# A change to a kernel

A Trainium2 kernel in raw Bass. Each change is traced through the code before it is run; then its result is given, and at the end why.

## The inputs

From the reference program:

~~~python
D_MODEL = 1024
BATCH = 1
SEQ = 256
DEPTH = 2
CTX_LEN = 256
GRID_W = 64
N_MIXERS = 2
N_HEADS = 16
N_KV_HEADS = 4
HEAD_DIM = D_MODEL // N_HEADS
KV_GROUP = N_HEADS // N_KV_HEADS
ROPE_PAIRS_PER_AXIS = HEAD_DIM // 4
ROPE_THETA = 10000.0
Q_BLOCK = 128
CONV_WIDTH = 31
CONV_PAD = CONV_WIDTH // 2
D_FF = (((8 * D_MODEL + 2) // 3 + 255) // 256) * 256
N_CONV_LAYERS = (DEPTH + N_MIXERS - 1) // N_MIXERS
N_ATTN_LAYERS = DEPTH // N_MIXERS
N_MOD = 6
EPS = 1e-6
HEAD_DIM_2 = 64
ROPE_DIMS = HEAD_DIM_2 // 4
ROPE_THETA_2 = 500000.0
CONV_W = 3
CONV_WIDTH_2 = 512
DIFF_HEADS = 4
DIFF_V_DIM = 2 * HEAD_DIM_2
NSA_HEADS = 8
NSA_GROUPS = 2
NSA_HPG = NSA_HEADS // NSA_GROUPS
CMP_BLOCK = 32
CMP_STRIDE = 16
SEL_BLOCK = 64
SEL_TOPK = 16
N_LOCAL_SEL = 2
WINDOW = 512
PHI_HIDDEN = 128
BRANCH_WIDTH = 512
N_BRANCHES = 3
D_FF_2 = 2816
ALPHA = (2 * DEPTH) ** 0.25
BETA = (8 * DEPTH) ** -0.25
LN_EPS = 1e-5
NEG = -1e30
BIG = 1e30
D_IN = sum(COL_SIZES)
def setup_inputs(seed=0):
    out = dict(first_inputs(seed))
    for name, value in second_inputs(seed + 1).items():
        if name != "x":
            out[name + "_2"] = value
    return out
def setup_inputs(seed=0):
    import zlib
    import numpy as np
    out = dict(_drawn_inputs(seed))
    spreads = {}
    factors = {'conv_b_pw1': 8.0,
     'conv_b_dw': 7.356,
     'conv_ln_b': 8.0,
     'conv_b_pw2': 6.771,
     'attn_q_g': 8.0,
     'attn_k_g': 8.0,
     'diff_subln_2': 8.0,
     'nsa_cmp_pos_2': 7.119,
     'ffn_conv_b_2': 6.073}
    for name, (base, spread) in spreads.items():
        noise = np.random.default_rng([zlib.crc32(name.encode()), seed]).standard_normal(out[name].shape)
        drawn = base * np.exp(spread * noise) if base else spread * noise
        out[name] = __import__('jax').numpy.asarray(drawn.astype(out[name].dtype))
    for name, factor in factors.items():
        out[name] = (out[name] * factor).astype(out[name].dtype)
    return out
~~~

## The kernel

This version passes the check below. Parts that the changes do not touch are left out, as marked.

~~~python
import numpy as np
from contextlib import ExitStack
import concourse.bass as bass
from concourse import mybir
F32 = mybir.dt.float32
F32R = mybir.dt.float32r
ACT = mybir.ActivationFunctionType
ALU = mybir.AluOpType
AX = mybir.AxisListType.X
D = 1024
T = 256
FT = 22
PIECE = 1024
# ... lines 14 to 16 left out
AHEAD = NPIECE - 1
NEXT = NPIECE
ALPHA = 4 ** 0.25
HD = 64
SC = HD ** -0.5
# ... lines 22 to 28 stand in the diff
FFN1 = [11, 11]
FIRST = 4
MODS = {"S0": (0, 2, 2), "S1": (1, 2, 2), "C": (4, 4, 1), "N": (8, 2, 1), "F": (10, 3, 1), "A": (13, 3, 1),
        "T0": (16, 4, 1), "T1": (20, 2, 1), "G": (22, 2, 1)}
MOST = 4
# ... lines 34 to 38 left out
def stream_blocks():
# ... lines 40 to 43 left out
    def run(tiles, first, k0=0, kt=8, then=()):
        group(tiles[:first], k0, kt)
        mod(*then)
        for t in tiles[first:]:
            group([t], k0, kt)
    def cols(name, idx, c0, n, width):
        b.extend(("w", name, idx, k * 128, c0, n, width) for k in range(8))
    def mod(*names):
        for name in names:
            for g in mod_groups(name):
                b.extend(("raw", "w_mod", (g // 12,), k * 128, g % 12 * 512, 512, 512) for k in range(8))
    def ffn(up, down, l, parts, then=()):
        j0 = 0
        for n in parts:
            run([(name, (l,), c0 + j * 128) for j in range(j0, j0 + n) for name, c0 in up], FIRST, then=() if j0 else then)
            run([(down, (l,), m * 128) for m in range(8)], FIRST, j0, n)
            j0 += n
    w13 = (("ffn_w1", 0), ("ffn_w3", 0))
    pw1 = [("conv_w_pw1", (0,), (o + j) * 128) for j in range(8) for o in (8, 0)]
    mod("S0")
    group(pw1[:FIRST], 0, 4)
    mod("S1")
# ... lines 66 to 73 stand in the diff
    mod("A")
    run([("attn_wq", (0,), m * 128) for m in range(8)], 1)
    mod("T0", "T1")
    run([("attn_wo", (0,), m * 128) for m in range(8)], FIRST)
    ffn(w13, "ffn_w2", 1, FFN1, ["G"])
    for l in range(2):
        def z(*tiles, first=1):
# ... lines 81 to 100 left out
    out, at = [], 0
# ... lines 102 to 109 left out
    off, at = {}, 0
# ... lines 111 to 125 left out
    off, at = {}, 0
# ... lines 127 to 136 left out
    def sig(self, name, *points):
        if name not in self.sems:
            self.sems[name] = self.make(name)
        self.value[name] = self.value.get(name, 0) + 1
        for p in points:
            assert not self.final or self.point[p] == (name, self.value[name]), p
            assert self.final or p not in self.point, p
            self.point[p] = (name, self.value[name])
        return self.sems[name]
    def on(self, *point):
        if not self.final:
            return None, 0
        name, v = self.point[point]
        return self.sems[name], v
# ... lines 151 to 154 left out
        self.e, self.got = e, {}
    def wait_ge(self, s, v):
        if s is not None and v > self.got.get(id(s), 0):
            self.e.wait_ge(s, v)
            self.got[id(s)] = v
# ... lines 160 to 165 left out
class Slots:
    def __init__(self, ev):
        self.ev, self.bufs, self.turn, self.held, self.until, self.before = ev, {}, {}, {}, {}, {}
    def place(self, stage, name, kind, ids, aps):
        self.bufs[stage, name] = (kind, ids, aps)
        self.turn[stage, name] = 0
# ... lines 172 to 188 left out
    def at(self, key):
        if key not in self.until:
            return next(iter(self.until.values()))[1]
        return self.until[key][1]
def build(nc, wstream, vecs_d, const_d, xin, out):
# ... lines 194 to 204 left out
    blocks = [(at // PIECE, at % PIECE, blk[6], at % PIECE + blk[6] == PIECE, blk[0]) for at, blk in plan]
    ctx = ExitStack()
    with ctx:
        def sb(name, shape, dt=F32):
            return ctx.enter_context(nc.sbuf_tensor(name, shape, dt))
# ... lines 210 to 215 left out
        Y = sb("Y", [128, 4096])
# ... lines 217 to 219 left out
        MA = sb("MA", [128, 2, 4, 2, 8])
# ... lines 221 to 223 left out
        tmpb = sb("tmpb", [128, NTMP, 512])
        rtb = sb("rtb", [128, 2, T])
        def overlay(*specs):
            held = [nc.sbuf_tensor(name, shape, dt) for name, shape, dt in specs]
            got = [h.__enter__() for h in held]
# ... lines 229 to 235 stand in the diff
                       (f"NQ{l}", [128, 4, T], F32), (f"KD{l}", [128, 2, 2, T], F32), (f"VD{l}", [128, 2, 2, 2, 64], F32),
                       (f"YCh{l}", [128, 4, T], F32R), (f"YCl{l}", [128, 4, T], F32R)) for l in range(2)]
        FH = [overlay((f"fh{l}", [128, 16, T], F32R), (f"fl{l}", [128, 16, T], F32R)) for l in range(2)]
        banks = [ctx.enter_context(nc.psum_tensor(f"pb{i}", [128, 512], F32)) for i in range(8)]
        ev = Events(lambda name: ctx.enter_context(nc.semaphore(name)))
        sig, on, now = ev.sig, ev.on, ev.now
# ... lines 242 to 247 left out
        slots = Slots(ev)
        slots.place(0, "pm", "bank", [2, 3, 4, 1, 0], [banks[i][:, :] for i in (2, 3, 4, 1, 0)])
        slots.place(0, "pt", "bank", range(5, 7), [b[:, :] for b in banks[5:7]])
        slots.place(0, "pst", "bank", [7], [banks[7][:, :]])
        slots.place(0, "root", "root", range(3), [SM[:, 218 + 8 * i:226 + 8 * i] for i in range(3)])
        slots.place(0, "small", "small", range(8), [SM[:, 16 + 12 * i:28 + 12 * i] for i in range(8)])
        slots.place(-2, "pm", "bank", range(0, 5), [b[:, :] for b in banks[0:5]])
        slots.place(-2, "pt", "bank", range(5, 7), [b[:, :] for b in banks[5:7]])
        slots.place(-2, "pst", "bank", [7], [banks[7][:, :]])
# ... lines 257 to 269 stand in the diff
        scratch(1.3, sq=[1, 2, 3, 0], accb=[5], accc=[6], xz=[7, 4], s=[8, 9, 10])
        scratch(1.4, row=[0], root=[8, 9], rt=[1, 2, 3, 10], mt=[4, 5, 6, 7])
        scratch(2, hr=[1, 2, 3, 4, 7, 8], hq=[9, 10], wide=[5, 6])
        scratch(3, row=[0], p=[5, 6, 7, 8, 9, 10])
        scratch(4, row=[0], sq=[1, 2, 3], acc=[4], t=[5, 6, 7], s=[8, 9, 10])
        for l in range(2):
            scratch(9 + 10 * l, r=[2, 3, 4, 5, 6, 7, 8, 9, 10])
# ... lines 277 to 284 left out
        def con(name, a=0, b=None, p0=0, p1=128):
            n = dict(CONSTS)[name]
            return CON[p0:p1, coff[name] + a:coff[name] + (n if b is None else b)]
        def vec(name, i=0, n=1):
            return VEC[:, voff[name] + i:voff[name] + i + n]
# ... lines 290 to 305 left out
        def two(ap):
            return ap.rearrange("p (s t) -> p s t", s=2)
# ... lines 308 to 327 left out
        tile_turn, turn_tag = {}, {}
# ... lines 329 to 333 left out
        def on_pool(s):
            tag = turn_tag.get(s, "")
            if s in [tile_turn[key] + 5 for key in (("wo2", 0, 7), ("wo2", 1, 7), ("down2", 0, 1, 7))]:
                return True
            if tag == "wo" and s <= tile_turn["q", 7] + 5:
                return False
            if tag in ("wo", "wo2", "down2"):
                return True
            if tag == "pw1":
# ... lines 343 to 348 stand in the diff
                return s % 3 == 2
            return False
        def sync(e):
            w = Seen(e)
            def load(dst, src, s):
# ... lines 354 to 374 left out
        def tensor(e):
# ... lines 376 to 379 left out
            part = [-2]
            def block(kind):
                raw_ = kind == "raw"
                p, o, width, last, got = queue[raw_][at[raw_]]
# ... lines 384 to 386 left out
            def bank(ring, key, *until):
                for u in slots.take(part[0], ring, key, *until):
                    w.wait_ge(*u)
                return slots.at(key)
# ... lines 391 to 394 left out
            def lin_first(keys, kt, src, n, high, low, until=None, between=lambda k: None, idle=0):
                got = [bank("pm", ("lin",) + key, *(until(key) if until else [("ev",) + key])) for key in keys]
                warm(got[0], idle)
                for k in range(kt):
                    xh, xl = src(k)
# ... lines 400 to 415 left out
                    for ti, key in enumerate(keys):
                        p, last, hi = held[ti]
                        i = e.matmul(got[ti][:, 0:n], hi, xl, start=False, stop=k == kt - 1)
                        points = ([("wdone", p)] if last else []) + ([("lin",) + key] if k == kt - 1 else [])
# ... lines 420 to 422 left out
            def lin(keys, kt, src, n, xon, until=None, between=lambda k: None, idle=0):
                got = [bank("pm", ("lin",) + key, *(until(key) if until else [("ev",) + key])) for key in keys]
                warm(got[0], idle)
                for k in range(kt):
                    for ti, key in enumerate(keys):
# ... lines 428 to 432 left out
                        xh, xl = src(k)
# ... lines 434 to 440 left out
                        points = ([("wdone", p)] if last else []) + ([("lin",) + key] if k == kt - 1 else [])
# ... lines 442 to 448 left out
            def lin_tok(key, kind, n, tiles, src, xon, until):
                got = [bank("pm", ("lin", key, s), *until(s)) for s in range(tiles)]
                for k in range(8):
# ... lines 452 to 455 left out
                    xh, xl = src(k)
# ... lines 457 to 459 left out
                    for s in range(tiles):
# ... lines 461 to 464 left out
                        points = ([("wdone", p)] if last and s == tiles - 1 else []) + ([("lin", key, s)] if k == 7 else [])
                        if points:
                            i.then_inc(sig("pe_lin", *points), 1)
            def mod_half(name, m, half):
# ... lines 469 to 481 left out
                for c in range(4):
# ... lines 483 to 485 left out
                    if c % 2:
                        points = [("wdone", p)] + ([("modmm", name)] if last and c == 3 else [])
# ... lines 488 to 490 left out
            def feed(*names):
                pend.extend((name, m, half) for name in names for m in range(MODS[name][1]) for half in range(2))
            def bite(n):
                for name, m, half in pend[:n]:
                    mod_half(name, m, half)
                del pend[:n]
# ... lines 497 to 508 left out
            def sums(key, tile, b, n, start, stop, point, mat="mean", parts=1):
# ... lines 510 to 514 left out
            def quarters(S, tile, n, start, stop, point):
                b = slots.at(("stat", S))
                for c in range(4):
                    i = e.matmul(b[32 * c:32 * c + 32, 0:n // 4], con("mean", 0, 32), tile[:, c * n // 4:(c + 1) * n // 4],
                                 start=start, stop=stop)
                i.then_inc(sig("pe_stat", point), 1)
# ... lines 521 to 553 left out
            def acc_sums(S, n, until=None):
# ... lines 555 to 558 left out
                w.wait_ge(*on("sq", S, 7))
# ... lines 560 to 581 left out
            def x_sums(R, n, own=range(8)):
                bank("pst", ("stat", R), ("root", R))
                for k in range(8):
                    w.wait_ge(*on("sq", R, k))
# ... lines 586 to 601 left out
            def second(k):
                if k == 0:
                    bite(2)
                if k == 1:
                    bite(1)
                if k == 2:
                    mod_tr()
# ... lines 609 to 649 stand in the diff
                    bank("norm", ("stat", "cz"), ("rec", "cvm"))
# ... lines 651 to 668 stand in the diff
                lin([("pw2", m)], 8, H2, 512, hx("cn"))
            feed("F")
            sums3("y0", "r0", lambda: bite(1))
            widen("y0", 512, ("rdone", "r0", 7), idle=2)
            widen("r0", 512, ("mt", "n1", 7))
# ... lines 674 to 702 left out
            def head_sums(key, n):
                b = bank("pst", ("stat", key), ("root", key))
                w.wait_ge(*on("sq", key))
# ... lines 706 to 740 left out
            def a_scores(n0):
# ... lines 742 to 748 left out
                for t in range(3):
                    for n in (n0, n0 + 1):
                        rows = slice(64 * (n % 2), 64 * (n % 2) + 64)
# ... lines 752 to 802 left out
            for l in range(2):
# ... lines 804 to 814 left out
                def early(i):
# ... lines 816 to 819 left out
                    elif what[0] == "hidden":
                        b = bank("pst", ("hidrow", l), ("hidcopy", l))
                        for kv in range(2):
                            kb3 = slots.at(("kb", l, kv)).rearrange("p (l m) -> p l m", l=16)
                            w.wait_ge(*on("kbp", l, kv))
                            for half in range(2):
# ... lines 826 to 828 left out
                                for k in range(8):
                                    c = k % 4
                                    i_ = e.matmul(b[32 * c:32 * c + 32, 128 * kv:128 * kv + 128], kb3[:, half * 8 + k, :],
# ... lines 832 to 837 left out
                def hidden_sum():
# ... lines 839 to 841 left out
                    for kv in range(2):
                        i_ = e.matmul(b[:, 30 * kv:30 * kv + 30], t[:, 128 * kv:128 * kv + 128], con("blocks", 0, 30),
                                      start=True, stop=True)
                    i_.then_inc(sig("pe_cmp", ("hid", l)), 1)
                def hidden_w2():
# ... lines 847 to 850 left out
                    for g in range(2):
                        i_ = e.matmul(b[0:15, 64 + g * 64:128 + g * 64], gl[:, 30 + g * 15:45 + g * 15],
# ... lines 853 to 950 left out
                def n_values(hp):
# ... lines 952 to 959 left out
                    for br in range(2):
                        for h, y in halves:
                            e.matmul(y, VD[:, 0, br, h // 4, :], two(slots.at(("nT", l, h, br)))[:, 0, :], start=False, stop=False)
                        for h, y in halves:
                            i_ = e.matmul(y[:, 128:T], VD[:, 1, br, h // 4, :], two(slots.at(("nT", l, h, br)))[:, 1, 128:T],
# ... lines 965 to 996 left out
                def centered(F, keys, kt, src, xh, xo):
# ... lines 998 to 1003 left out
                    def token_sums(bk, o, t, start, stop, point):
                        for c in range(4):
                            i_ = e.matmul(bk[32 * c:32 * c + 32, o:o + T // 4], con("mean", 0, 32),
# ... lines 1007 to 1042 left out
        def scalar(e):
            w = Seen(e)
            nxt = [0]
            rows = []
            def hi_to(key, ahead=None):
                for s in range(nxt[0], reach(key, ahead) + 1):
                    p = split_of[s]
                    w.wait_ge(*landed(p))
                    if s >= NPIECE:
                        w.wait_ge(*on("wdone", split_of[s - NPIECE]))
                    e.activation(whi[:, s % NPIECE, :], raw[:, p % NRAW, :], ACT.Copy).then_inc(sig("act_hi", ("hi", p)), 1)
                    nxt[0] = s + 1
            def buf(stage, ring, key, *until):
                for u in slots.take(stage, ring, key, *until):
                    w.wait_ge(*u)
                return slots.at(key)
# ... lines 1059 to 1077 left out
            def acc_square(stage, S, k, src, shape=lambda t: t, last=7):
# ... lines 1079 to 1082 left out
                e.activation(shape(t), src, ACT.Square).then_inc(sig("act_sq", ("sq", S, k)), 1)
            def z_square(stage, S, k, slot):
# ... lines 1085 to 1090 left out
                for s in range(2):
                    i = e.activation(t[:, s * T:(s + 1) * T], Y[:, k * 512 + s * T:k * 512 + (s + 1) * T], ACT.Square,
                                     scale=MA[:, 0, slot, s, k:k + 1])
                i.then_inc(sig("act_sq", ("sq", key, k)), 1)
            def root_y(stage, S, R):
                t = buf(stage, "root", ("root", S), ("spread", S), ("root", R))
                w.wait_ge(*con_in)
                w.wait_ge(*on("sums", S + "c"))
                e.activation(t[:, 0:128], slots.at(("stat", S))[:, 0:128], ACT.Sqrt, bias=con("eps6")).then_inc(
                    sig("act_root", ("root", S)), 1)
            def root_x(stage, S, R):
                t = buf(stage, "root", ("root", R), ("spread", R))
                w.wait_ge(*on("mean2", R))
                e.activation(t[:, 0:128], slots.at(("root", S))[:, 128:256], ACT.Sqrt, bias=con("eps6")).then_inc(
                    sig("act_root", ("root", R)), 1)
            def x_square(R, k, n):
# ... lines 1107 to 1109 left out
                e.activation(two(t) if n == 512 else t[:, 0:T], src, ACT.Square).then_inc(sig("act_sq", ("sq", R, k)), 1)
            def modulated(S, l, shift, segs, k):
                t = slots.at(("mt", S, k))
                w.wait_ge(*on("mod", l, 2 * shift + k // 4))
                w.wait_ge(*on("mt", S, k))
                for s in range(segs):
                    i = e.activation(Hh[:, k * 512 + s * T:k * 512 + (s + 1) * T], t[:, s * T:(s + 1) * T], ACT.Identity,
                                     bias=mvec(l, shift, s, k))
# ... lines 1118 to 1120 left out
            e.activation(csz[:, :, 2 * MOST - 2:2 * MOST], vec("c", 0, 16).rearrange("p (s k) -> p k s", s=2), ACT.Silu).then_inc(
# ... lines 1122 to 1127 left out
            e.activation(XM[:, :], slots.at(("stat", "x0"))[:, 0:128], ACT.Copy).then_inc(sig("act_root", ("xm",)), 1)
# ... lines 1129 to 1131 left out
            for k in range(8):
                modulated("n0", 0, 0, 2, k)
                if k == 0:
                    hi_to(("pw1", 0), -2)
                if k == 3:
                    row(1, "S1")
                    hi_to(("pw1", 0), -1)
# ... lines 1139 to 1168 stand in the diff
            w.wait_ge(*on("sums", "cv"))
            e.activation(t[:, 256:384], slots.at(("stat", "cz"))[:, 0:128], ACT.Square).then_inc(sig("act_root", ("cm2",)), 1)
            w.wait_ge(*on("cvar"))
            e.activation(t[:, 0:128], t[:, 0:128], ACT.Sqrt, bias=con("eps6")).then_inc(sig("act_root", ("root", "cv")), 1)
            preload(ACT.Silu)
            for k in range(8):
                t = slots.at(("ct", k))
                w.wait_ge(*on("ct", k))
                e.activation(t, t, ACT.Silu, bias=vec("conv_ln_b", k), scale=vec("conv_ln_g", k)).then_inc(
                    sig("act_x", ("csl", k)), 1)
                w.wait_ge(*on("csl", k))
                e.activation(H2(k)[0], t, ACT.Copy).then_inc(sig("act_x", ("xh", "cn", k)), 1)
                if k == 1:
                    row(1, "N")
            for m in range(8):
# ... lines 1184 to 1190 left out
                e.activation(y, slots.at(("lin", "pw2", m)), ACT.Identity, bias=vec("conv_b_pw2", m)).then_inc(
# ... lines 1192 to 1209 left out
            def ffn(l, parts, n, Yk, stage):
                j0 = 0
                for pi, cnt in enumerate(parts):
                    def hidden(j):
# ... lines 1214 to 1216 left out
                        e.activation(hid(l, j - j0, n)[0], slots.at(("fs", l, j))[:, 0:n], ACT.Copy).then_inc(
# ... lines 1218 to 1635 left out
        def vector(e):
            w = Seen(e)
            nxt = [0]
            def lo_to(key, ahead=None):
                for s in range(nxt[0], reach(key, ahead) + 1):
                    nxt[0] = s + 1
                    if on_pool(s):
                        continue
                    p = split_of[s]
                    i = s % NPIECE
                    w.wait_ge(*on("hi", p))
                    e.tensor_tensor(wlo[:, i, :], raw[:, p % NRAW, :], f32(whi[:, i, :]), ALU.subtract).then_inc(
                        sig("dve_lo", ("lo", p)), 1)
            def buf(stage, ring, key, *until):
                for u in slots.take(stage, ring, key, *until):
                    w.wait_ge(*u)
                return slots.at(key)
# ... lines 1653 to 1662 left out
                e.tensor_tensor(acc, acc, slots.at(("sq", S, k))[:, 0:n], ALU.add).then_inc(sig("dve_acc", *points), 1)
# ... lines 1664 to 1770 left out
            def residual_norm(stage, R, S, l0, slot0, N, l1, slot1, shift, ready=None):
# ... lines 1772 to 1795 left out
                def mt(k):
# ... lines 1797 to 1804 left out
                    i.then_inc(sig("dve_x", ("mt", N, k)), 1)
                def low(k):
                    t = slots.at(("mt", N, k))
                    w.wait_ge(*on("xh", N, k))
# ... lines 1809 to 1812 left out
                    i.then_inc(sig("dve_x", ("xl", N, k)), 1)
                rt(0)
                w.wait_ge(*on("rt", R, 0))
                e.tensor_tensor(X[:, 0:2, 0, :], X[:, 0:2, 0, :], two(slots.at(("rt", R, 0))), ALU.add).then_inc(
# ... lines 1817 to 1842 left out
            def first_norm(k):
                if k == 1:
                    lo_to(("pw1", 0), -2)
                if k == 3:
                    mod_add("S1")
                    mod_scale(0, 0, 1, 0, 1.0, 4, 8)
                if k in (4, 6):
                    lo_to(("pw1", 0), k // 2 - 3)
# ... lines 1851 to 1857 stand in the diff
                    u = U[:, k, :, i:i + T]
                    wt = vec("conv_w_dw", i * 8 + k)
                    points = [("tap", k, i)] + ([("cv", k)] if i == CONVW - 1 else [])
                    if i == 0:
                        w.wait_ge(*on("u", k))
                        c = e.tensor_scalar(y, u, wt, vec("conv_b_dw", k), ALU.mult, ALU.add)
                    else:
                        w.wait_ge(*on("tap", k, i - 1))
                        c = e.scalar_tensor_tensor(out=y, in0=u, scalar=wt, in1=y, op0=ALU.mult, op1=ALU.add)
                    c.then_inc(sig("dve_conv", *points), 1)
                del taps[:n]
            for j in range(8):
# ... lines 1870 to 1873 left out
                w.wait_ge(*on("ev", "pw1", 2 * j))
                w.wait_ge(*on("lin", "pw1", 2 * j + 1))
                e.scalar_tensor_tensor(out=U[:, j, :, PAD:PAD + T], in0=two(slots.at(("lin", "pw1", 2 * j + 1))),
                                       scalar=vec("conv_b_pw1", j), in1=two(t), op0=ALU.add, op1=ALU.mult).then_inc(
# ... lines 1878 to 1881 left out
            def shift(k):
                y = Y[:, k * 512:(k + 1) * 512]
                w.wait_ge(*on("shift"))
                w.wait_ge(*on("cv", k))
                e.tensor_tensor(y, y, slots.at("shift"), ALU.subtract).then_inc(sig("dve_y", ("fin", k)), 1)
            tap(20)
# ... lines 1888 to 1903 stand in the diff
            e.tensor_tensor(t[:, 0:128], slots.at(("stat", "cv"))[:, 0:128], t[:, 256:384], ALU.subtract).then_inc(
                sig("dve_rec", ("cvar",)), 1)
            w.wait_ge(*on("root", "cv"))
            e.reciprocal(t[:, 0:128], t[:, 0:128]).then_inc(sig("dve_rec", ("rec", "cv")), 1)
            w.wait_ge(*on("rec", "cv"))
            e.tensor_tensor(t[:, 128:256], z, t[:, 0:128], ALU.mult).then_inc(sig("dve_rec", ("rec", "cvm")), 1)
            def conv_lo(k):
# ... lines 1911 to 1917 stand in the diff
                w.wait_ge(*on("spread", "cvm"))
                w.wait_ge(*on("ctm", k))
                e.tensor_tensor(t, t, slots.at(("spread", "cvm")), ALU.subtract).then_inc(sig("dve_x", ("ct", k)), 1)
            conv_scaled(0)
# ... lines 1922 to 1939 left out
            def ffn(l, parts, n, Yk):
                j0 = 0
                for pi, cnt in enumerate(parts):
                    def low(j):
                        hi, lo = hid(l, j - j0, n)
                        w.wait_ge(*on("hidh", l, j))
                        e.tensor_tensor(lo, slots.at(("fs", l, j))[:, 0:n], f32(hi), ALU.subtract).then_inc(
# ... lines 1947 to 2113 left out
            for l in range(2):
# ... lines 2115 to 2240 left out
                        e.tensor_tensor(s3[:, par:8:2, :], slots.at(("cs", l, qt, par))[:, 0:60].rearrange("p (h n) -> p h n", h=4),
                                        con("cmpadd", qt * 15, qt * 15 + 15).rearrange("p (o n) -> p o n", o=1).broadcast_to((128, 4, 15)),
                                        ALU.add).then_inc(sig("dve_cmp", ("cadd", l, qt, par)), 1)
# ... lines 2244 to 2351 left out
                            e.tensor_tensor(mg, mg, t2, ALU.add).then_inc(sig("dve_y", ("mgadd" if br == 1 else "mg", l, m)), 1)
# ... lines 2353 to 2356 left out
                def centered(F, keys, then):
# ... lines 2358 to 2360 left out
                    def less(m):
                        points = [("cent", l, F, m)] + ([("less4", l, F)] if m == 3 else [])
                        e.tensor_tensor(ysl(m), ysl(m), s, ALU.subtract).then_inc(sig("dve_y", *points), 1)
# ... lines 2364 to 2369 left out
                    part = slots.at(("mean4", l, F))[:, T:2 * T]
# ... lines 2371 to 2411 left out
                    e.tensor_tensor(ds, ds, ysl(7), ALU.add).then_inc(sig("dve_y", ("ldsum", l, F)), 1)
# ... lines 2413 to 2423 left out
                        e.tensor_tensor(ysl(k), ysl(k), db, ALU.subtract).then_inc(sig("dve_y", ("lessd", l, F, k)), 1)
# ... lines 2425 to 2453 left out
                for pi, cnt in enumerate(FFN1):
# ... lines 2455 to 2461 left out
                        e.tensor_tensor(FH[l][1][:, j - j0, :], slots.at(("cv", l, j))[:, T:2 * T], f32(FH[l][0][:, j - j0, :]),
                                        ALU.subtract).then_inc(sig("dve_hid", ("fl", l, j)), 1)
                    for j in range(j0, j0 + cnt):
                        t = slots.at(("cv", l, j))
                        for s in range(2):
                            key = ("up2", l, j, s)
                            bk = slots.at(("lin",) + key)
                            cv = t[:, s * T:(s + 1) * T]
# ... lines 2470 to 2472 left out
                            e.scalar_tensor_tensor(out=cv[:, 1:T], in0=bk[:, 0:T - 1], scalar=vec("ffn_conv_w_2", c + 44),
                                                   in1=cv[:, 1:T], op0=ALU.mult, op1=ALU.add).then_inc(sig("dve_hid", ("cv1", l, j, s)), 1)
                            w.wait_ge(*on("cv1", l, j, s))
                            e.scalar_tensor_tensor(out=cv[:, 2:T], in0=bk[:, 0:T - 2], scalar=vec("ffn_conv_w_2", c),
                                                   in1=cv[:, 2:T], op0=ALU.mult, op1=ALU.add).then_inc(
# ... lines 2478 to 2498 left out
        def gpsimd(e):
            w = Seen(e)
            nxt = [0]
            def lo_to(key, ahead=None):
                for s in range(nxt[0], reach(key, ahead) + 1):
                    nxt[0] = s + 1
                    if not on_pool(s):
                        continue
                    p = split_of[s]
                    i = s % NPIECE
                    w.wait_ge(*on("hi", p))
                    for c in range(0, PIECE, 256):
                        last = e.tensor_tensor(wlo[:, i, c:c + 256], raw[:, p % NRAW, c:c + 256], f32(whi[:, i, c:c + 256]),
                                               ALU.subtract)
                    last.then_inc(sig("pool_lo", ("lo", p)), 1)
            def residual(R, segs):
                for k in (1, 3, 5, 7):
                    t = slots.at(("rt", R, k))
                    xs = X[:, 0:2, k, :] if segs == 2 else X[:, 0, k, :]
                    w.wait_ge(*on("rt", R, k))
                    e.tensor_tensor(xs, xs, two(t) if segs == 2 else t[:, 0:T], ALU.add).then_inc(sig("pool_x", ("x", R, k)), 1)
            e.memset(csz[:, :, :], 0.0).then_inc(sig("pool_pad", ("zero",)), 1)
            e.memset(U[:, :, :, 0:PAD], 0.0)
# ... lines 2522 to 2542 stand in the diff
                    e.tensor_tensor(X[:, 0:2, k, :], X[:, 0:2, k, :], two(slots.at(("rt", R, k))), ALU.add).then_inc(
                        sig("pool_x", ("x", R, k)), 1)
            added("r0")
            added("r1")
# ... lines 2547 to 2549 left out
            for m in range(2):
                for x, point in ((K1h, "k1h"), (K1l, "k1l")):
                    w.wait_ge(*on(point, m))
                    for o in (0, 64):
                        points = [("k1s", m)] if o and point == "k1l" else []
                        e.tensor_copy(x[64 - o:128 - o, 2 * m + 1, :], f32(x[o:o + 64, 2 * m, :])).then_inc(sig("pool_q", *points), 1)
# ... lines 2556 to 2564 left out
            for l in range(2):
                st = 10 + 10 * l
                KD = MIX[l][4]
                for br in range(2):
# ... lines 2569 to 2574 left out
                    for o in (0, 64):
                        points = [("kds", l, br)] if o else []
                        e.tensor_copy(KD[64 - o:128 - o, br, 1, :], KD[o:o + 64, br, 0, :]).then_inc(sig("pool_q", *points), 1)
# ... lines 2578 to 2612 left out
        for engine in (tensor, scalar, vector, gpsimd, sync):
# ... lines 2614 to 2632 left out
def const_array():
# ... lines 2634 to 2657 left out
    put("causal", np.concatenate([np.zeros((128, 128)), np.where(i[None, :] <= i[:, None], 0.0, -1e30)], 1))
    ok = np.concatenate([(np.arange(15) * 16 + 31)[None, :] <= (q * 128 + i)[:, None] for q in range(2)], 1)
    put("cmpok", ok.astype(np.float32))
    put("cmpadd", np.where(ok, 0.0, -1e30))
    put("eps6", np.full((128, 1), 1e-6))
# ... lines 2663 to 2670 stand in the diff
    def put(name, m):
        v[:m.shape[0], off[name]:off[name] + m.shape[1]] = m
    def cols(x):
        return np.asarray(x).reshape(-1, 128).T
    for name in ("c", "c_ctx", "b_mod", "norm_g", "conv_b_dw", "conv_ln_g", "conv_ln_b",
# ... lines 2676 to 2689 left out
def stream_array(a):
    plan, total = stream_plan()
    w = np.zeros((total // PIECE, 128, PIECE), np.float32)
    for at, (kind, name, idx, r0, c0, n, width) in plan:
        dst = w[at // PIECE, :, at % PIECE:at % PIECE + n]
        src = np.asarray(a[name])[idx]
        rows = src[r0:r0 + 128]
# ... lines 2697 to 2705 left out
def kernel(**inputs):
# ... lines 2707 to 2718 left out
    aps = [nc.dram_tensor(n, v.shape, F32, kind="ExternalInput").ap() for n, v in arrays.items()]
# ... lines 2720 to 2722 left out
    got = np.asarray(r.results[0]["out"])
    return np.ascontiguousarray(got.T)[None]
~~~

## The check

Each version is built for the chip and then run in the instruction-level simulator with its race detector on. The run must end, and the outputs must be finite and agree with the reference within bounds. A version can fail by a data race, a semaphore race, a deadlock, NaN or inf, wrong values, a read of memory that it has not written, or a refusal by the build. The simulator fills memory that was never written with NaN and refuses most reads of bytes that still belong to an earlier tile.

## Change 1, to the kernel above

~~~diff
--- before.py
+++ after.py
@@ -22,7 +22,11 @@
 LAM_INIT = [0.8 - 0.6 * float(np.exp(-0.3 * l)) for l in range(2)]
 CONVW = 31
 PAD = 15
-CONV_DVE = (0, 1, 2, 3)
+CONV_DVE = (0, 1, 3, 4)
+CONV_SIDE = 2
+CONV_PE = 5
+NPE = 8 - CONV_PE
+DVE_TAPS = {0: 31, 1: 31, 3: 31, 4: 31}
 CHUNK = 8
 CHUNKS = [(i, min(CHUNK, CONVW - i)) for i in range(0, CONVW, CHUNK)]
 FFN0 = [8, 7, 7]
@@ -66,8 +70,7 @@
     group(pw1[:FIRST], 4, 4)
     for t in pw1[FIRST:]:
         group([t])
-    mod("C")
-    run([("conv_w_pw2", (0,), m * 128) for m in range(8)], FIRST, then=["N"])
+    run([("conv_w_pw2", (0,), m * 128) for m in range(8)], FIRST, then=["C", "N"])
     ffn(w13, "ffn_w2", 0, FFN0, ["F"])
     run([("attn_wk", (0,), m * 128) for m in range(2)], 2)
     cols("attn_wv", (0,), 0, 256, 256)
@@ -229,7 +232,7 @@
             for h in reversed(held):
                 h.__exit__(None, None, None)
             return got
-        U, DG = overlay(("U", [128, 8, 2, 286], F32), ("DG", [128, 3, 4, CHUNK, 32], F32))
+        U, DG = overlay(("U", [128, 8, 2, 286], F32), ("DG", [128, 3, NPE, CHUNK, 32], F32))
         HID = [overlay((f"hid_h{l}", [128, 4096], F32R), (f"hid_l{l}", [128, 4096], F32R)) for l in range(2)]
         K1h, K1l, V1 = overlay(("K1h", [128, 4, 512], F32R), ("K1l", [128, 4, 512], F32R), ("V1", [128, 4, 4, 64], F32))
         MIX = [overlay((f"DQ{l}", [128, 4, T], F32), (f"DK{l}", [128, 4, T], F32), (f"DV{l}", [128, 2, 512], F32),
@@ -257,13 +260,15 @@
         slots.place(-1, "pm", "bank", [0], [banks[0][:, :]])
         slots.place(-1, "mods", "bank", [1], [banks[1][:, :]])
         slots.place(-1, "norm", "bank", [2, 3], [b[:, :] for b in banks[2:4]])
-        slots.place(-1, "conv", "bank", range(4, 8), [b[:, :] for b in banks[4:8]])
+        slots.place(-1, "conv", "bank", range(5, 8), [b[:, :] for b in banks[5:8]])
         slots.place(0, "dg", "dg", range(3), [DG[:, i, :, :, :] for i in range(3)])
         slots.place(0, "rt", "rt", range(2), [rtb[:, i, :] for i in range(2)])
         def scratch(stage, **rings):
             for name, ids in rings.items():
                 slots.place(stage, name, "tmp", ids, [tmpb[:, i, :] for i in ids])
         scratch(1, row=[0], sq=[1, 2, 3], acc=[4], t=[5, 6, 7], s=[8, 9, 10])
+        scratch(1.02, tp=[5, 6, 7], part=[4])
+        scratch(1.06, ct=[5, 6, 7])
         scratch(1.1, sq=[1, 2, 3, 0], acc=[4], accb=[5], accc=[6], xz=[7, 10], root=[8, 9])
         scratch(1.2, rt=[1, 2, 3, 10], mt=[4, 5, 6, 7])
         scratch(1.25, row=[0])
@@ -343,6 +348,8 @@
                 return s > 5 and s % 3 == 0
             if tag == "q":
                 return s % 3 != 2
+            if s in (tile_turn["pw1", 15] + 3, tile_turn["pw1", 15] + 4):
+                return True
             if tag in ("z", "ya", "gate", "mz", "mb"):
                 return s % 3 == 0
             if tag == "up2":
@@ -609,41 +616,43 @@
             singles([("pw1", 2 * j + s) for j in range(8) for s in range(2)], FIRST, 8, H2, 512, hh("n0"), hx("n0"), between=second, idle=3)
             feed("C")
             part[0] = -1
-            got = [bank("conv", ("conv", r), ("fin", 4 + r)) for r in range(4)]
+            got = [bank("conv", ("conv", ct), ("fin", CONV_PE + ct), ("sq", "cv", CONV_PE + ct)) for ct in range(NPE)]
             def norm_sums(k, first, last):
                 w.wait_ge(*on("fin", k))
                 quarters("cz", Y[:, k * 512:(k + 1) * 512], 512, first, last, ("zsum", k))
                 w.wait_ge(*on("sq", "cv", k))
                 quarters("cv", slots.at(("sq", "cv", k)), 512, first, last, ("sums", "cv") if last else ("xsum", "cv", k))
+            bank("norm", ("stat", "cs"), ("root", "cs"))
+            w.wait_ge(*on("cv", 0))
+            quarters("cs", Y[:, 0:512], 512, True, False, ("zsum", "cs"))
+            w.wait_ge(*on("cv", 1))
+            quarters("cs", Y[:, 512:1024], 512, False, True, ("sums", "cs"))
             w.wait_ge(*on("pad"))
-            for ct in range(4):
-                w.wait_ge(*on("u", 4 + ct))
             for i_ in range(CONVW + 1):
                 c, q = i_ // CHUNK, i_ % CHUNK
                 w.wait_ge(*on("dg", c))
                 if i_ == CONVW:
                     w.wait_ge(*on("shift"))
                 dg = DG[:, c % 3, :, :, :]
-                for ct in range(4):
+                for ct in range(NPE):
+                    if i_ == 0:
+                        w.wait_ge(*on("u", CONV_PE + ct))
                     for r in range(4):
                         rows = slice(32 * r, 32 * r + 32)
-                        src = U[rows, 4 + ct, :, i_:i_ + T] if i_ < CONVW else two(slots.at("shift")[rows, :])
-                        i = e.matmul(two(got[r][32 * ct:32 * ct + 32, :]), dg[rows, ct, q, :], src, start=i_ == 0, stop=i_ == CONVW)
-                if i_ == CONVW:
-                    i.then_inc(sig("pe_conv", ("dgused", c), *[("conv", r) for r in range(4)]), 1)
-                elif q == CHUNK - 1:
-                    i.then_inc(sig("pe_conv", ("dgused", c)), 1)
+                        to = 32 * ((r + ct) % 4)
+                        src = U[rows, CONV_PE + ct, :, i_:i_ + T] if i_ < CONVW else two(slots.at("shift")[rows, :])
+                        i = e.matmul(two(got[ct][to:to + 32, :]), dg[rows, ct, q, :], src, start=i_ == 0, stop=i_ == CONVW)
+                    if i_ == CONVW:
+                        i.then_inc(sig("pe_conv", ("conv", ct), *([("dgused", c)] if ct == NPE - 1 else [])), 1)
+                    elif q == CHUNK - 1 and ct == NPE - 1:
+                        i.then_inc(sig("pe_conv", ("dgused", c)), 1)
+                if i_ == 24:
+                    feed("N")
                 if i_ % 3 == 2 and i_ < 30:
                     bite(1)
                     if i_ == 29:
                         mod_tr("mods")
-                if i_ == 8:
-                    bank("norm", ("stat", "cs"), ("root", "cs"))
-                    w.wait_ge(*on("cv", 0))
-                    quarters("cs", Y[:, 0:512], 512, True, False, ("zsum", "cs"))
-                    w.wait_ge(*on("cv", 1))
-                    quarters("cs", Y[:, 512:1024], 512, False, True, ("sums", "cs"))
-                if i_ == 13:
+                if i_ == 3:
                     w.wait_ge(*on("root", "cs"))
                     widen("cs", 512, ("shift",), ring="norm")
                 if i_ == 24:
@@ -651,18 +660,16 @@
                     bank("norm", ("stat", "cv"), ("cvar",))
                     norm_sums(0, True, False)
                     norm_sums(1, False, False)
-            feed("N")
-            norm_sums(2, False, False)
-            norm_sums(3, False, False)
+            for k in range(2, CONV_PE):
+                norm_sums(k, False, False)
             bite(1)
-            for k in range(4, 8):
+            for k in range(CONV_PE, 8):
                 norm_sums(k, False, k == 7)
             bite(1)
             part[0] = 0
             r = slots.at(("root", "cv"))
             widen("cv", 512, ("ctm", 7), r=r[:, 0:128], idle=2)
             widen("cvm", 512, ("ct", 7), r=r[:, 128:256])
-            bite(2)
             lin_first([("pw2", m) for m in range(FIRST)], 8, H2, 512, hh("cn"), hx("cn"))
             mod_tr("pst")
             for m in range(FIRST, 8):
@@ -1139,30 +1146,54 @@
                 if k == 4:
                     hi_to(("pw1", 0), 0)
             w.wait_ge(*rest_in)
+            side = [(CONV_SIDE, i) for i in range(CONVW)] + [(k, i) for k in CONV_DVE for i in range(DVE_TAPS[k], CONVW)]
+            def side_taps(n):
+                for k, i in side[:n]:
+                    wt = vec("conv_w_dw", i * 8 + k)
+                    w.wait_ge(*on("u", k))
+                    u = U[:, k, :, i:i + T]
+                    if k == CONV_SIDE and i == 0:
+                        e.activation(two(Y[:, k * 512:(k + 1) * 512]), u, ACT.Identity, bias=vec("conv_b_dw", k), scale=wt).then_inc(
+                            sig("act_tap", ("side", k, i)), 1)
+                    elif i == DVE_TAPS.get(k):
+                        t = buf(1.02, "part", ("part", k), ("cv", k))
+                        e.activation(two(t), u, ACT.Copy, scale=wt).then_inc(sig("act_tap", ("side", k, i)), 1)
+                    else:
+                        t = buf(1.02, "tp", ("tp", k, i), ("added", k, i))
+                        e.activation(two(t), u, ACT.Copy, scale=wt).then_inc(sig("act_tap", ("side", k, i)), 1)
+                del side[:n]
             for j in range(8):
                 hi_to(("pw1", 2 * j))
+                if j > 2:
+                    side_taps(3)
                 t = buf(1, "s", ("sg", j), ("ev", "pw1", 2 * j + 1))
                 w.wait_ge(*on("lin", "pw1", 2 * j))
                 e.activation(t, slots.at(("lin", "pw1", 2 * j)), ACT.Sigmoid, bias=vec("conv_b_pw1", 8 + j)).then_inc(
                     sig("act_ev", ("ev", "pw1", 2 * j)), 1)
                 hi_to(("pw1", 2 * j + 1))
+                if j > 2:
+                    side_taps(3)
             def conv_square(k):
                 t = buf(1, "sq", ("sq", "cv", k), ("sums", "cv") if k == 7 else ("xsum", "cv", k))
-                w.wait_ge(*on("fin", k))
-                e.activation(t, Y[:, k * 512:(k + 1) * 512], ACT.Square).then_inc(sig("act_sq", ("sq", "cv", k)), 1)
+                if k < CONV_PE:
+                    w.wait_ge(*on("fin", k))
+                    i = e.activation(t, Y[:, k * 512:(k + 1) * 512], ACT.Square)
+                else:
+                    w.wait_ge(*on("conv", k - CONV_PE))
+                    i = e.activation(t, slots.at(("conv", k - CONV_PE)), ACT.Square, bias=vec("conv_b_dw", k))
+                i.then_inc(sig("act_sq", ("sq", "cv", k)), 1)
             preload(ACT.Sqrt)
             t = buf(1, "s", ("root", "cs"), ("spread", "cs"))
             w.wait_ge(*on("sums", "cs"))
             e.activation(t[:, 0:128], slots.at(("stat", "cs"))[:, 0:128], ACT.Copy, scale=4.0).then_inc(
                 sig("act_root", ("root", "cs"), ("rec", "cs")), 1)
-            t = buf(1, "s", "shift", ("conv", 3), ("fin", 3))
+            t = buf(1, "s", "shift", ("conv", NPE - 1), ("fin", 4), ("fin", CONV_SIDE))
             w.wait_ge(*on("spread", "cs"))
             e.activation(t, slots.at(("spread", "cs")), ACT.Copy).then_inc(sig("act_ev", ("shift",)), 1)
+            side_taps(len(side))
             conv_square(0)
             conv_square(1)
-            hi_to(("pw1", 15), 1)
             row(1, "C")
-            hi_to(("pw1", 15), 4)
             for k in range(2, 8):
                 conv_square(k)
             t = buf(1, "s", ("root", "cv"), ("spread", "cvm"))
@@ -1851,7 +1882,8 @@
             modulated("n0", "x0", 0, 0, 0, 2, first_norm)
             w.wait_ge(*rest_in)
             w.wait_ge(*on("pad"))
-            taps = [(k, i) for pair in (CONV_DVE[c:c + 2] for c in range(0, len(CONV_DVE), 2)) for i in range(CONVW) for k in pair]
+            taps = [(k, i) for pair in (CONV_DVE[c:c + 2] for c in range(0, len(CONV_DVE), 2)) for i in range(CONVW) for k in pair
+                    if i < DVE_TAPS[k]]
             def tap(n=1):
                 for k, i in taps[:n]:
                     y = two(Y[:, k * 512:(k + 1) * 512])
@@ -1888,16 +1920,21 @@
             shift(0)
             shift(1)
             tap(len(taps))
-            shift(2)
+            for k in CONV_DVE:
+                if DVE_TAPS[k] < CONVW:
+                    y = Y[:, k * 512:(k + 1) * 512]
+                    w.wait_ge(*on("tap", k, DVE_TAPS[k] - 1))
+                    w.wait_ge(*on("added", k, CONVW - 1))
+                    e.tensor_tensor(y, y, slots.at(("part", k)), ALU.add).then_inc(sig("dve_conv", ("cv", k)), 1)
             shift(3)
-            lo_to(("pw1", 15), 2)
+            shift(4)
             mod_add("C")
-            for r in range(4):
-                w.wait_ge(*on("conv", r))
-                e.tensor_scalar(Y[:, (4 + r) * 512:(5 + r) * 512], slots.at(("conv", r)), vec("conv_b_dw", 4 + r), None,
-                                ALU.add).then_inc(sig("dve_y", ("fin", 4 + r)), 1)
+            for ct in range(NPE):
+                k = CONV_PE + ct
+                w.wait_ge(*on("conv", ct))
+                e.tensor_scalar(Y[:, k * 512:(k + 1) * 512], slots.at(("conv", ct)), vec("conv_b_dw", k), None,
+                                ALU.add).then_inc(sig("dve_y", ("fin", k)), 1)
             mod_scale(0, 1, 2, 1, 0.0)
-            lo_to(("pw1", 15), 4)
             t = slots.at(("root", "cv"))
             z = slots.at(("stat", "cz"))[:, 0:128]
             w.wait_ge(*on("cm2"))
@@ -1911,7 +1948,7 @@
                 w.wait_ge(*on("xh", "cn", k))
                 e.tensor_tensor(H2(k)[1], slots.at(("ct", k)), f32(H2(k)[0]), ALU.subtract).then_inc(sig("dve_x", ("xl", "cn", k)), 1)
             def conv_scaled(k):
-                t = buf(1, "t", ("ct", k), ("xl", "cn", k))
+                t = buf(1.06, "ct", ("ct", k), ("xl", "cn", k))
                 w.wait_ge(*on("spread", "cv"))
                 e.tensor_tensor(t, Y[:, k * 512:(k + 1) * 512], slots.at(("spread", "cv")), ALU.mult).then_inc(
                     sig("dve_x", ("ctm", k)), 1)
@@ -2522,21 +2559,47 @@
             e.memset(U[:, :, :, PAD + T:], 0.0).then_inc(sig("pool_pad", ("pad",)), 1)
             w.wait_ge(*rest_in)
             w.wait_ge(*con_in)
-            for c, (i0, n) in enumerate(CHUNKS):
-                if c == 3:
-                    lo_to(("pw1", 15), 0)
+            def diagonals(c):
+                i0, n = CHUNKS[c]
                 for u in slots.take(0, "dg", ("dg", c), ("dgused", c)):
                     w.wait_ge(*u)
                 dg = DG[:, c % 3, :, :, :]
                 taps = vec("conv_w_dw", i0 * 8, n * 8).rearrange("p (q k) -> p q k", k=8)
-                for ct in range(4):
+                for ct in range(NPE):
                     i = e.tensor_tensor(dg[:, ct, 0:n, :],
                                         con("blocks").rearrange("p (o m) -> p o m", o=1).broadcast_to((128, n, 32)),
-                                        taps[:, :, 4 + ct:5 + ct].broadcast_to((128, n, 32)), ALU.mult)
+                                        taps[:, :, CONV_PE + ct:CONV_PE + ct + 1].broadcast_to((128, n, 32)), ALU.mult)
                 if n < CHUNK:
-                    i = e.tensor_scalar(dg[:, :, n, :], con("blocks").rearrange("p (o m) -> p o m", o=1).broadcast_to((128, 4, 32)),
+                    i = e.tensor_scalar(dg[:, :, n, :], con("blocks").rearrange("p (o m) -> p o m", o=1).broadcast_to((128, NPE, 32)),
                                         -1.0, None, ALU.mult)
                 i.then_inc(sig("pool_dg", ("dg", c)), 1)
+            side = [(CONV_SIDE, i) for i in range(CONVW)] + [(k, i) for k in CONV_DVE for i in range(DVE_TAPS[k], CONVW)]
+            def side_adds(n):
+                for k, i in side[:n]:
+                    first = 0 if k == CONV_SIDE else DVE_TAPS[k]
+                    if i > first:
+                        y = Y[:, k * 512:(k + 1) * 512] if k == CONV_SIDE else slots.at(("part", k))
+                        w.wait_ge(*on("side", k, i))
+                        w.wait_ge(*(on("added", k, i - 1) if i > first + 1 else on("side", k, first)))
+                        points = [("added", k, i)] + ([("cv", k)] if k == CONV_SIDE and i == CONVW - 1 else [])
+                        e.tensor_tensor(y, y, slots.at(("tp", k, i)), ALU.add).then_inc(sig("pool_tap", *points), 1)
+                del side[:n]
+            for c in range(3):
+                diagonals(c)
+            for j in range(8):
+                lo_to(("pw1", 2 * j))
+                if j > 2:
+                    side_adds(3)
+                lo_to(("pw1", 2 * j + 1))
+                if j > 2:
+                    side_adds(3)
+            side_adds(1 if len(side) < 8 else 8)
+            diagonals(3)
+            side_adds(len(side))
+            y = Y[:, CONV_SIDE * 512:(CONV_SIDE + 1) * 512]
+            w.wait_ge(*on("shift"))
+            w.wait_ge(*on("cv", CONV_SIDE))
+            e.tensor_tensor(y, y, slots.at("shift"), ALU.subtract).then_inc(sig("pool_tap", ("fin", CONV_SIDE)), 1)
             def added(R):
                 for k in range(1, 8):
                     w.wait_ge(*on("rt", R, k))
@@ -2663,8 +2726,9 @@
     put("eps5", np.full((128, 1), 1e-5))
     return c
 def block_order():
-    i = np.arange(512)
-    return np.concatenate([i, 512 + 128 * (i % 128 // 32) + 32 * (i // 128) + i % 32])
+    i = np.arange(128 * CONV_PE)
+    o = np.arange(128 * NPE)
+    return np.concatenate([i, 128 * CONV_PE + 128 * (o // 128) + 32 * ((o % 128 // 32 + o // 128) % 4) + o % 32])
 def vec_array(a):
     off, n = vec_plan()
     v = np.zeros((128, n), np.float32)
~~~

### Trace

1. Hunks in order.
   - Constants: DVE tiles (0,1,3,4), side tile 2, PE tiles 5 to 7 (NPE=3), 31 taps each.
   - Stream: C's raw blocks move behind the first four pw2 tiles, followed by N.
   - DG shrinks from 4 to NPE.
   - Ring "conv" loses bank 4; rings tp=[5,6,7], part=[4] and ct=[5,6,7] are added.
   - on_pool claims pieces +3 and +4 after pw1 15.
   - Tensor: output bank per ct with rotated quadrants, "cs" sums before the loop, feed("N") at 24.
   - Scalar: tap products, and squares read from the conv banks.
   - Vector: a new tile set. Pool: diagonals, adds and fin of tile 2.
   - block_order rotates.

2. Does every tile get all its taps and a "fin"? `taps` pairs (0,1) and (3,4), 31 taps each, and `("cv", k)` comes at tap 30. The filter `i < DVE_TAPS[k]` drops none, so "part" is never taken and the DVE partial-add loop is empty. Tile 2 has i=0 written to Y by ScalarE with bias, then products 1 to 30 added by Pool, the last carrying `("cv", 2)`. Fins are 0, 1, 3, 4 by Vector, 2 by Pool, and 5 to 7 from the banks. All eight exist.

3. Pool's chain on Y tile 2. For i=1, Pool waits on side(2,1), then on side(2,0), the Y write. For i=2 it waits on side(2,2) and added(2,1). For i=30 it waits on added(2,29). The final subtraction waits on shift and cv 2. Each Pool read after a Pool write has a semaphore wait.

4. Can the tp ring of three jam? At j=3 ScalarE first issues i=0,1,2 (two slots), then i=3,4,5. Tap 4 needs added 1, which Pool issues at j=3 before its `lo_to(("pw1", 7))`. At j=4, taps 6,7,8 need 3,4,5, which Pool adds after that lo_to; the hi pieces it reads come before ScalarE's second three taps. At j=7, 5*6=30 taps have gone and one remains. ScalarE issues tap 30 after shift. Pool has len(side)=1, adds it, then builds diagonals(3). Shift needs "spread cs", which TensorE makes at i_=3 with dg 0 only. TensorE needs dg 3 first at i_=24. No cycle here.

5. Is "cs" safe ahead of the loop? TensorE waits on cv 0 and cv 1, which come from Vector taps needing only U. The norm ring gives stat cs bank 2 and spread cs bank 3. Later, stat cz takes bank 2 after root cs, and stat cv takes bank 3 after shift. ScalarE makes both without TensorE passing i_=3.

6. The conv loop. For ct=0, r=0..3 goes to quadrants 0,1,2,3; ct=1 to 1,2,3,0; ct=2 to 2,3,0,1. Bank ct is 5+ct. At i_=0 start is set for every matmul: first_mm clears bank × quadrant, and the four quadrants of a bank are separate, so no group clears another's. At i_=31, c=3 and q=7, the -1 block that Pool writes at index n=7. `("conv", ct)` is on r=3's last matmul, and matmuls complete in order.

7. Four row tiles now write one bank, where each had its own before. The Trainium skill's PSUM page quotes the vendor against different row tiles in one bank, while its measured error is for one bank × quadrant. For fixed ct, quadrant to belongs to exactly one r in every i_, so no bank × quadrant sees two row tiles. By the measured rule this is clean; by the quoted wording some risk remains.

8. Is block_order right? The old map was its own inverse; the new one for ct=1 is not, so direction matters. If U position (ct, r) holds channel 128*(5+ct)+32*((r+ct)%4), the matmul puts it in output quadrant (r+ct)%4, the natural place. The list with conv_b_dw, conv_ln_g and conv_ln_b appears to go through plain `cols`, so outputs are natural and U is permuted. With indexing by the order, this agrees. The indexing lines are left out.

9. Squares from PSUM: `slots.at(("conv", k - CONV_PE))` with bias conv_b_dw equals the square of the Y that Vector writes, shift already subtracted. The bank's release names both fin and sq, so reuse is safe. But are ScalarE's and Vector's reads ordered? Both wait only on `("conv", ct)`. ScalarE's square 5 also needs the sq slot freed by xsum 2, square 6 by xsum 3 and square 7 by xsum 4; none of these waits on fin 5, 6 or 7. The two reads may coincide, which on silicon raises a bank collision. They are two reads of unchanged bytes, so the values have no data hazard.

10. Bites: C has 4*2=8 halves, taken at i_=2,5,...,23. N's four are at 26, 29 and the two later bites, so removing bite(2) balances. The first N half may need row C out of its bank. ScalarE reaches row C after squares 0 and 1, which need only fins 0 and 1, so that holds. The bodies of mod_half and mod_tr are left out.

11. Stream: pw2's four first-group pieces (8*4*128/1024) now precede C. Their hi conversions depend on `hi_to(("pw1", 15))` reaching +4 and not past C and N, and reach and NPIECE are left out. The removed explicit calls stopped at 4, and on_pool marks +3 and +4, which fits a lookahead of four. Pool's lo_to in the j loop serves those two.

12. The s ring: sg 7 is in slot 10, cs in 8, shift in 9, cv in 10. Shift is held until conv 2, fin 4 and fin 2; Vector's subtractions of 0, 1 and 3 come before 4, so every reader is covered. The ct ring reuses tp's slots through the same slot table, after the adds. DG gets smaller, so space is no concern.

13. Legality: Pool touches only SBUF. ScalarE's Copy takes a [128,1] scale, which the activation allows. Vector's conv read has one PSUM input.

14. Weighing: the riskiest new access is the pair of reads of banks 5 to 7 in step 9; its reuse is closed by `("fin", CONV_PE + ct), ("sq", "cv", CONV_PE + ct)`, but concurrency is not closed. After it come the row tiles of step 7 and the unseen reach. Values, counts and waits otherwise agree. The forecast is a pass, with a PSUM bank conflict as the main alternative.

Verdict before the run: it passes the check (chance of passing: 60 in 100).

### Result

The version failed with a data race.

~~~text
PsumBankConflict: PSUM bank conflict (core 0): Activation READ(pb5) and the earlier DVE READ(pb5) both use PSUM bank 5, partitions 0-31, and nothing orders them: the earlier instruction is DVE instruction #197 and engine Activation is only synchronized with DVE instructions through #195.
Prior Instruction I-5048 : DVE TensorScalarPtr wait:S[pe_conv]>=4 out=[dt.float32@Y_set+2560:[[4096, 128], [1, 512]]] in=[dt.float32@pb5_set:[[512, 128], [1, 512]], dt.float32@VEC_set+445:[[1500, 128], [1, 1]]] op0=AluOpType.add reverse0=False op1=AluOpType.bypass reverse1=False apply_transpose=False is_tensor_scalar_addr=False is_scalar_tensor_tensor=False is_tensor_tensor_scan=False negate_second_output=False  update:S[dve_y]++1
Current Instruction I-1423 : ACT Activation wait:S[pe_conv]>=4 out=[dt.float32@tmpb_set+512:[[5632, 128], [1, 512]]] in=[dt.float32@pb5_set:[[512, 128], [1, 512]], dt.float32@VEC_set+445:[[1500, 128], [1, 1]], 1, 0] func=ActivationFunctionType.Square  update:S[act_sq]++1
~~~

## Trying a fix

Step 9 found this. DVE #197 is `("fin", 5)`, reading pb5 into Y_set+2560; Activation I-1423 squares pb5. Both wait only for `S[pe_conv]>=4`, while Activation knows DVE through #195. Each square of a conv bank, tiles 6 and 7 included, must wait for its own fin.

~~~diff
--- before.py
+++ after.py
@@ -1181,4 +1181,5 @@
                 else:
                     w.wait_ge(*on("conv", k - CONV_PE))
+                    w.wait_ge(*on("fin", k))
                     i = e.activation(t, slots.at(("conv", k - CONV_PE)), ACT.Square, bias=vec("conv_b_dw", k))
                 i.then_inc(sig("act_sq", ("sq", "cv", k)), 1)
~~~

After `fin` the Vector read of the bank is complete, so ScalarE's square cannot meet it, in banks 5, 6 and 7 alike. No cycle is visible: Vector's fins need the conv points and row C's work, which ScalarE issues before square 2, and none needs square 5, 6 or 7. No slot or increment is added. What remains is a fault that this stop hid, in the later pw2 pieces or values. Chance of passing: 77 in 100.

The patched version passed the check.

The run confirms that the added `w.wait_ge(*on("fin", k))` cures the fault for banks 5, 6 and 7; the patched version was not run on a chip. It gives up the overlap of the two reads and keeps the direct squares. The cause's "must wait for its own fin" is too strong: VectorE's read could wait for the square instead. That VectorE's fins need row C's work rests on the left-out body of `mod_add`.

## Why change 1 failed

The Trainium skill's PSUM page gives the rule: two engines on one bank × quadrant collide, read with read included. Before the change ScalarE waited on `("fin", k)` and squared Y in SBUF, so `conv_square` never touched the bank. A chip would be harmed if the reads overlap: the page's measured overlapping reads gave status 1004 and mostly wrong data.

The trace in hindsight. Step 9 found the exact pair, and said that the two reads may coincide, "which on silicon raises a bank collision". Its error was to close with "so the values have no data hazard": the PSUM page's measured collisions between two readers gave wrong data although the bytes were unchanged, and the check reports the unordered pair. Step 14 then left the concurrency open yet forecast a pass.

Step 7's concern about row tiles is settled as far as the check goes: the patched version keeps the rotated `to` in one bank per `ct`, and each quadrant receives one row tile. The page's quoted wording is broader than its measured error, and a simulator pass does not decide the chip.

To carry over. When a change lets a second engine read a PSUM bank directly, check that one engine's read waits on the other's; a shared wait on the producing matmul orders neither, and two such reads of one bank × quadrant that can overlap are a conflict.
